# A change to a kernel

A Trainium2 kernel in raw Bass. Each change is traced through the code before it is run; then its result is given, and at the end why.

## The inputs

From the reference program:

~~~python
D_MODEL = 2048
BATCH = 1
SEQ = 256
DEPTH = 2
GRID_W = 64
CTX_LEN = 256
N_MIXERS = 2
EPS = 1e-6
GLA_HEADS = 4
GLA_KEY_DIM = D_MODEL // 2
GLA_VAL_DIM = D_MODEL
GLA_DK = GLA_KEY_DIM // GLA_HEADS
GLA_DV = GLA_VAL_DIM // GLA_HEADS
GLA_GATE_RANK = 16
GLA_GATE_NORM = 16.0
GLA_CHUNK = 64
GLA_IN_DIM = 2 * GLA_KEY_DIM + 2 * GLA_VAL_DIM
DIFF_HEAD_DIM = 128
DIFF_HEADS = D_MODEL // (2 * DIFF_HEAD_DIM)
DIFF_VAL_DIM = 2 * DIFF_HEAD_DIM
DIFF_WIDTH = DIFF_HEADS * DIFF_VAL_DIM
DIFF_IN_DIM = 4 * DIFF_WIDTH
Q_BLOCK = 128
ROPE_BASE = 10000.0
kernel_name = "hybrid_gla_diffattn_prefix_dit"
_drawn_inputs = setup_inputs
def setup_inputs(seed: int = 0) -> dict:
    key = jax.random.key(seed)
    ks = jax.random.split(key, 24)
    n_a = (DEPTH + N_MIXERS - 1) // N_MIXERS
    n_b = DEPTH // N_MIXERS
    nrm = jax.random.normal
    f32 = jnp.float32
    D = D_MODEL
    return {
        "x": nrm(ks[0], (BATCH, SEQ, D), f32),
        "c": nrm(ks[1], (BATCH, D), f32),
        "ctx": nrm(ks[2], (BATCH, CTX_LEN, D), f32),
        "c_ctx": nrm(ks[3], (D,), f32),
        "norm_w": 1.0 + 0.02 * nrm(ks[4], (DEPTH, D), f32),
        "ada_w": nrm(ks[5], (DEPTH, D, 3 * D), f32) * D ** -0.5,
        "ada_b": 0.02 * nrm(ks[6], (DEPTH, 3 * D), f32),
        "gla_w_in": nrm(ks[7], (n_a, D, GLA_IN_DIM), f32) * D ** -0.5,
        "gla_gate_a1": nrm(ks[8], (n_a, 2, D, GLA_GATE_RANK), f32) * D ** -0.5,
        "gla_gate_a2": nrm(ks[9], (n_a, 2, GLA_GATE_RANK, GLA_KEY_DIM), f32) * GLA_GATE_RANK ** -0.5,
        "gla_gate_b": 0.1 * nrm(ks[10], (n_a, 2, GLA_KEY_DIM), f32),
        "gla_gn_w": 1.0 + 0.02 * nrm(ks[11], (n_a, GLA_DV), f32),
        "gla_w_out": nrm(ks[12], (n_a, GLA_VAL_DIM, D), f32) * GLA_VAL_DIM ** -0.5,
        "diff_w_in": nrm(ks[13], (n_b, D, DIFF_IN_DIM), f32) * D ** -0.5,
        "diff_qn_w": 1.0 + 0.02 * nrm(ks[14], (n_b, 2, DIFF_HEAD_DIM), f32),
        "diff_kn_w": 1.0 + 0.02 * nrm(ks[15], (n_b, 2, DIFF_HEAD_DIM), f32),
        "diff_lam": 0.1 * nrm(ks[16], (n_b, 4, DIFF_HEAD_DIM), f32),
        "diff_subln_w": 1.0 + 0.02 * nrm(ks[17], (n_b, DIFF_VAL_DIM), f32),
        "diff_w_out": nrm(ks[18], (n_b, DIFF_WIDTH, D), f32) * DIFF_WIDTH ** -0.5,
    }
def setup_inputs(seed=0):
    import zlib
    import numpy as np
    out = dict(_drawn_inputs(seed))
    spreads = {}
    factors = {'norm_w': 3.164,
     'gla_gn_w': 5.721,
     'diff_qn_w': 8.0,
     'diff_kn_w': 8.0,
     'diff_subln_w': 8.0}
    for name, (base, spread) in spreads.items():
        noise = np.random.default_rng([zlib.crc32(name.encode()), seed]).standard_normal(out[name].shape)
        drawn = base * np.exp(spread * noise) if base else spread * noise
        out[name] = __import__('jax').numpy.asarray(drawn.astype(out[name].dtype))
    for name, factor in factors.items():
        out[name] = (out[name] * factor).astype(out[name].dtype)
    return out
~~~

## The kernel

This version passes the check below. Parts that the changes do not touch are left out, as marked.

~~~python
import math
from contextlib import ExitStack
import numpy as np
import concourse.bass as bass
from concourse import mybir
F32 = mybir.dt.float32
F32R = mybir.dt.float32r
I32 = mybir.dt.int32
ACT = mybir.ActivationFunctionType
ALU = mybir.AluOpType
AX = mybir.AxisListType
P = 128
D = 2048
NT = 4
TOK = NT * P
X0, X1, C0, C1 = range(NT)
NK = D // P
CW = 512
PAIRS = NK // 2
RING = 4
EPS = 1e-6
GRID_W = 64
ROPE_BASE = 10000.0
G_HEADS, G_DK, G_DV, G_RANK = 4, 256, 512, 16
# ... lines 25 to 33 left out
HALF_COLS = D // 2
HALVES = 8
WEIGHS = HALVES * NK
GATE0, SHIFT1, SCALE1, GATE1 = range(4)
def weigh_places():
    at_ = []
    for h in range(G_HEADS):
        c = 3 * h
        if h > 0:
            at_ += [(c, 5, 1 if h < 3 else 2), (c, 6, 1), (c, 7, 1), (c + 1, 0, 1), (c + 1, 1, 1)]
        at_ += [(c + 1, 3, 1), (c + 1, 7, 2), (c + 2, 0, 1), (c + 2, 1, 1), (c + 2, 3, 1)]
        if h < G_HEADS - 1:
            at_ += [(c + 2, 6, 2 if h < 2 else 1), (c + 3, 0, 1)]
            at_ += [(c + 3, 1, 1)] if h < 2 else []
            at_ += [(c + 3, 3, 3)]
        if h == 0:
            at_ += [(c + 3, 4, 2), (c + 3, 5, 1)]
    at_ += [(OUT0, 3, 4), (OUT0, 5, 2), (OUT0, 6, 1), (OUT0, 7, 2), (OUT0 + 1, 0, 1), (OUT0 + 1, 1, 1)]
    for c in (OUT0 + 1, OUT0 + 2):
        at_ += [(c, 3, 1), (c, 4, 2), (c, 5, 2), (c, 6, 2), (c, 7, 2), (c + 1, 0, 1), (c + 1, 1, 1)]
    at_ += [(OUT0 + 3, 3, 1), (OUT0 + 3, 4, 2), (OUT0 + 3, 5, 1)]
    for h in range(1, A_HEADS - 1):
        c = DIFF + 2 * h
        at_ += [(c, 1, 1), (c, 7, 2), (c + 1, 0, 2), (c + 1, 1, 1)]
    return at_
def weigh_table():
    table = []
    for c, p, n in weigh_places():
        at_ = c * PAIRS + p
        for _ in range(n):
            m = len(table)
            if m < WEIGHS and not (m and m % NK == 0 and at_ < table[-1] + 2) and (m < 6 * NK or c > DIFF):
                table.append(at_)
    assert len(table) == WEIGHS and table[6 * NK - 1] <= (OUT0 + 3) * PAIRS + 6
    return table
WEIGH_AT = weigh_table()
SUM_AT = [WEIGH_AT[NK * i + NK - 1] - 2 for i in range(HALVES)]
SUM_OUT = [n + 4 for n in SUM_AT]
COLUMNS_AT = {SUM_AT[3] + 4: 1, SUM_AT[5] + 2: 2}
# ... lines 73 to 75 left out
GROUPS = ((0, 4, 0, 8), (4, 4, 8, 16), (8, 4, 16, 24), (12, 2, 24, 28), (14, 2, 28, 32))
# ... lines 77 to 86 left out
def quad_landed(n):
    slot, _ = startup_slot(n)
    return 16 * sum(8 // GROUPS[group_of(m)][1] for m in range(n + 1) if startup_slot(m)[0] == slot)
# ... lines 90 to 92 left out
def landed(c, p):
    return 16 * (2 * sum(pieces(i) for i in range(c)) + pieces(c) * (p // RING + 1))
# ... lines 95 to 106 left out
    return DIFF + h + 1 + h // 2
BANKS1 = DIFF + 3 * A_HEADS // 2
V_C, V_CCTX, V_NORM, V_GATEB, V_GN, V_LAM, V_SUB, V_ROWS = 0, 16, 32, 64, 80, 84, 88, 90
class Steps:
    def __init__(self, eng, sem):
        self.eng, self.sem, self.n = eng, sem, 0
    def step(self, ins):
        ins.then_inc(self.sem, 1)
        self.n += 1
    def wait(self):
        self.eng.wait_ge(self.sem, self.n)
def build(nc, io, out):
    with ExitStack() as ctx:
        def sb(name, shape, dt=F32):
            return ctx.enter_context(nc.sbuf_tensor(name, shape, dt))
        def sem(name):
            return ctx.enter_context(nc.semaphore(name))
        hi = sb("acts_hi", [P, NK, TOK], F32R)
        lo = sb("acts_lo", [P, NK, TOK], F32R)
        w_hi = sb("w_hi", [P, RING, 2, CW], F32R)
        w_lo = sb("w_lo", [P, RING, 2, CW], F32R)
        a1 = sb("a1", [P, NK + 1, 2, 2, G_RANK], F32R)
        raw = sb("w_raw", [P, RING, 2, CW])
        ada_w = sb("ada_w", [P, 2, 4, CW])
        ada_rows = sb("ada_rows", [P, CW])
        gate_sums = sb("gate_sums", [P, CW])
        u_at = -(-nc.sbuf_base // 32) * 32
        u = sb("u", [P, NT, D])
        work_at = -(-nc.sbuf_base // 32) * 32
        work = sb("work", [P, 10752])
        ident = sb("ident_sb", [P, P])
        ones = sb("ones", [P, P])
# ... lines 139 to 146 stand in the diff
        sel = sb("sel_sb", [P, 12 + 33])
        mod = sb("mod", [P, 4, NK, 2])
        d1m = sb("d1m", [P, NT, P])
        d2m = sb("d2m", [P, NT, P])
        g_tot = sb("g_tot", [P, NT])
        stat = sb("stat", [P, 4, 8])
        x1_sq = sb("x1_sq", [P, NT, 4])
        smx = sb("softmax_stat", [P, 4, 4])
        lam = sb("lam", [P, 8])
        def view(at, *shape):
            n = int(np.prod(shape))
            v = work[:, at:at + n]
            if len(shape) == 1:
                return v
            names = "abcd"[:len(shape)]
            kw = {names[i]: shape[i] for i in range(1, len(shape))}
            return v.rearrange(f"p ({' '.join(names)}) -> p {' '.join(names)}", **kw)
        xT = view(0, NK, TOK)
        a1_raw = work[0:2 * NK, NT * D:NT * D + P * G_RANK].rearrange("e (p r) -> e p r", r=G_RANK)
        raw_quads = raw[:].rearrange("p r j n -> p (r j) n")
        u_quads = u[:].rearrange("p t (j n) -> p t j n", n=CW)
        quad_slot = [ada_w[:, 0], ada_w[:, 1], raw_quads[:, 4:8]] + [u_quads[:, t] for t in range(NT)]
        quad_slot.append(raw_quads[:, 0:4])
        vec1 = view(10240, P)
        vec2 = view(10368, P)
        lam_pr = view(10496, 2)
        qkT = view(0, 4, TOK)
        v_sb = view(2048, NT, CW)
        bcum = view(4096, 4, TOK)
        silu_g = view(4096, NT, CW)
        t0 = 6144
        ln_t = view(t0, 4, TOK)
        qh = view(t0, TOK)
        kb = view(t0 + 512, TOK)
        q2 = view(t0 + 1024, TOK)
        k2 = view(t0 + 1536, TOK)
# ... lines 183 to 193 left out
        x1T = view(0, NK, TOK)
        gate_row = view(NK * TOK, 2, CW)
# ... lines 196 to 200 left out
        kT_hi = nc.alloc_sbuf_tensor_at("kT_hi", [P, 2, TOK], F32R, offset=work_at + 4 * 5888)
        qT_hi = nc.alloc_sbuf_tensor_at("qT_hi", [P, 2, 2 * P], F32R, offset=work_at + 4 * 6912)
        kT_lo = a1[:].rearrange("p k d a r -> p (k d a r)")[:, 0:2 * TOK].rearrange("p (m t) -> p m t", m=2)
# ... lines 204 to 220 left out
        bank = [ctx.enter_context(nc.psum_tensor(f"bank{i}", [P, CW], F32)) for i in range(8)]
        def x1_bank(k):
            return bank[(4, 5, 6, 4)[k % 4] if k < 12 else (4, 5, 7, 4)[k % 4]]
        vec_in, const_in, a1_in, a2_in = (sem(n) for n in ("vec_in", "const_in", "a1_in", "a2_in"))
# ... lines 225 to 240 left out
        half_sum, half_out = sem("half_sum"), sem("half_out")
# ... lines 242 to 257 left out
        def moved(k):
            if k in ACT_TILES:
                return xT_act, ACT_TILES.index(k) + 1
            return xT_dve, k + 1 - sum(i < k for i in ACT_TILES)
# ... lines 262 to 265 left out
        a1_hi_ok, a1_ok, z_ok, zT_ok = (sem(n) for n in ("a1_hi_ok", "a1_ok", "z_ok", "zT_ok"))
        logit_ok = sem("logit_ok")
        logit_out = sem("logit_out")
# ... lines 269 to 277 left out
        u_ok = sem("u_ok")
# ... lines 279 to 305 left out
        def _(sp):
# ... lines 307 to 309 left out
            def startup_quad(n):
# ... lines 311 to 313 left out
                elif 7 <= n < 11:
                    sp.wait_ge(xt_ok, NK)
                elif 11 <= n < 13:
                    sp.wait_ge(ada_used, n - 6)
                elif n >= 13:
                    sp.wait_ge(ada_used, n - 5)
                first, count, begin, _ = GROUPS[group_of(n)]
                i, cols = n - begin, slice(first * P, (first + count) * P)
# ... lines 322 to 325 left out
            def modulation_tile(m):
# ... lines 327 to 332 left out
                first = part * D + i % 2 * HALF_COLS
                sp.dma_start(ada_tile[:, m % 2], io["ada_w"][layer][k * P:(k + 1) * P, first:first + HALF_COLS])\
# ... lines 335 to 352 left out
            def load_pair(c, p, parts):
                moves = parts(p)
                sp.wait_ge(w_split, c * PAIRS + (p + 1))
                for dst, src in moves:
                    sp.dma_start(dst, src).then_inc(raw_in[p % RING], 16)
            def side_by_side(w, first, second):
                n = CW // 2
                def parts(p):
                    slot = raw[:, p % RING]
                    return [(slot[:, :, n:CW], w[:, 2 * p:2 * p + 2, bass.ds(second, n)]),
                            (slot[:, :, 0:n], w[:, 2 * p:2 * p + 2, bass.ds(first, n)])]
                return parts
            def one_range(w, first):
                def parts(p):
                    return [(raw[:, p % RING], w[:, 2 * p:2 * p + 2, bass.ds(first, CW)])]
                return parts
            def load_chunk(c, parts, following):
                for p in range(PAIRS):
                    if p < RING:
                        if c > 0:
                            load_pair(c, p + RING, parts)
                    elif following is not None:
                        load_pair(c + 1, p - RING, following)
                    for m in range(WEIGHS):
                        if c * PAIRS + p == (6 if m < 2 else WEIGH_AT[m - 2]):
                            modulation_tile(m)
            wg = io["gla_w_in"][0].rearrange("(k p) n -> p k n", p=P)
            wo = io["gla_w_out"][0].rearrange("(k p) n -> p k n", p=P)
            wd = io["diff_w_in"][0].rearrange("(k p) n -> p k n", p=P)
            w1 = io["diff_w_out"][0].rearrange("(k p) n -> p k n", p=P)
            key0, val0, gate0 = 1024, 2048, 4096
            def q_and_k(h):
                return side_by_side(wg, h * G_DK, h * G_DK + key0)
            def gla_head(h, following):
                if h > 0:
                    sp.wait_ge(logit_ok, h * 4)
# ... lines 389 to 396 stand in the diff
                v, g = one_range(wg, h * G_DV + val0), one_range(wg, h * G_DV + gate0)
                load_chunk(c, q_and_k(h), v)
                load_chunk(c + 1, v, g)
                load_chunk(c + 2, g, following)
            def out0(j, following):
                load_chunk(j + OUT0, one_range(wo, j * CW), following)
            def k_and_v(h):
                return side_by_side(wd, h * A_DV + D, h * A_DV + 2 * D)
            def attention_head(h, following):
                c = h * 2 + DIFF
                q_and_g = side_by_side(wd, h * A_DV, h * A_DV + 3 * D)
                load_chunk(c, k_and_v(h), q_and_g)
                load_chunk(c + 1, q_and_g, following)
            def first_chunk(g):
                first, count, begin, end = GROUPS[g]
                split_at = end if count == 2 else end - 1 if g == 0 else end - 2
                for n in range(begin, split_at):
                    startup_quad(n)
                if g < 2:
                    sp.wait_ge(ada_used, 4 if g == 0 else 7)
                load_pair(0, first // 2, q_and_k(0))
                if count == 4:
                    for n in range(split_at, end):
                        startup_quad(n)
                    load_pair(0, first // 2 + 1, q_and_k(0))
            for g in range(STARTS):
                first_chunk(g)
            gla_head(0, q_and_k(1))
            for h in range(1, G_HEADS - 1):
                gla_head(h, q_and_k(h + 1))
            gla_head(G_HEADS - 1, one_range(wo, 0))
            for j in range(0, 3):
# ... lines 429 to 434 left out
            def out1(i):
                def parts(p):
                    j, kp = out1_pair(i * PAIRS + p)
# ... lines 438 to 451 left out
        def _(act):
# ... lines 453 to 455 left out
            def split(c, p):
                act.wait_ge(raw_in[p % RING], landed(c, p))
                act.wait_ge(pair_done, c * PAIRS + (p + 1))
                act.activation(w_hi[:, p % RING], raw[:, p % RING], ACT.Copy).then_inc(w_hi_ok, 1)
                for i in BY_ACT:
                    if SUM_OUT[i] == c * PAIRS + p:
# ... lines 462 to 486 left out
            act.dma_start(work[0:2 * NK, NT * D:NT * D + P * G_RANK],
# ... lines 488 to 494 left out
            def group_rows(g):
# ... lines 496 to 499 left out
                act.activation(ada_rows[:, 0:count * P], bank[6 + g % 2][:, 0:count * P], ACT.Copy).then_inc(row_ok, 1)
            def first_highs(g):
                first, count, _, _ = GROUPS[g]
                for k in range(first, first + count):
                    act.wait_ge(hf_ok, k + 1)
                    act.activation(hi[:, k, :], xT[:, k], ACT.Copy).then_inc(hi_ok, 1)
            def half_rows(i):
# ... lines 507 to 509 left out
                act.activation(ada_rows[:], bank[7][:], ACT.Copy).then_inc(half_out, 1)
            rsqrt(1, NT)
            for k in ACT_TILES:
                act.wait_ge(xt_ok, k + 1)
                act.activation(xT[:, k], bank[k % 6][:], ACT.Copy).then_inc(xT_act, 1)
# ... lines 515 to 517 left out
            act.activation(a1[:, NK].rearrange("p d a r -> p (d a r)"), ones[:, 0:4 * G_RANK], ACT.Copy)
            act.activation(a1[:, 0:NK, :, 0],
                           bank[5][:].rearrange("p (r d k) -> p k d r", r=G_RANK, d=2), ACT.Copy).then_inc(a1_hi_ok, 1)
            for g, (first, count, _, _) in enumerate(GROUPS):
                if count == 4:
                    split(0, first // 2)
                group_rows(g)
                first_highs(g)
                split(0, (first + count) // 2 - 1)
            def decays(h, n):
                b = bcum[:, n, :]
                act.wait_ge(d_ok, h * 4 + (n + 1))
                st.step(act.activation(k2, q2, ACT.Exp, scale=-1.0 / G_NORM))
                act.activation(qh, b, ACT.Exp, scale=1.0 / G_NORM)
                act.activation(kb, kb, ACT.Exp, scale=-1.0 / G_NORM)
                act.activation(q1, q1, ACT.Exp, scale=1.0 / G_NORM)
                act.activation(k1, k1, ACT.Exp, scale=-1.0 / G_NORM)
                last = 0 if n < 2 else P - 1
                act.activation(g_tot[:], b.rearrange("p (t s) -> p t s", s=P)[:, :, last], ACT.Exp,
                               scale=1.0 / G_NORM)
                st.wait()
                act.activation(q2, q2, ACT.Exp, scale=1.0 / G_NORM).then_inc(e_ok, 1)
            def head_columns_out(h):
                for i in range(4):
                    act.wait_ge(ut0_t, 4 * h + i + 1)
                    act.activation(uT0[:, h, i], bank[4 + i % 3][:], ACT.Copy,
                                   scale=cols1[:, V_GN + i:V_GN + i + 1]).then_inc(uT0_ok, 1)
            def high_out0(p):
                for k in (2 * p, 2 * p + 1):
                    act.wait_ge(uT0_ok, k + 1)
                    act.wait_ge(pair_done, (OUT0 - 1) * PAIRS + (p + 1 + RING))
                    act.activation(hi[:, k, :], uT0[:, k // 4, k % 4], ACT.Copy).then_inc(hi_ok, 1)
            def high_last(i):
                act.wait_ge(ut0_t, 12 + i + 1)
                act.activation(hi[:, 12 + i, :], bank[4 + i % 3][:], ACT.Copy,
                               scale=cols1[:, V_GN + i:V_GN + i + 1]).then_inc(hi_ok, 1)
            def gla_head(h, first):
                c = h * 3
                if not first:
                    splits(c, range(4, 8))
                splits(c + 1, range(0, 1))
# ... lines 559 to 564 stand in the diff
                    st.wait()
                    st.step(act.activation(ln_t[:, n], ln_t[:, n], ACT.Exp, scale=-1.0))
                    st.wait()
                    act.activation(ln_t[:, n], ln_t[:, n], ACT.Ln, bias=1.0).then_inc(ln_ok, 1)
                splits(c + 1, range(4, 6))
                decays(h, 0)
                splits(c + 1, range(6, 8))
                splits(c + 2, range(0, 2))
                decays(h, 1)
                splits(c + 2, range(2, 3))
                for t in range(NT):
                    if t == NT - 1:
                        act.wait_ge(pair_done, c * PAIRS + (2 * PAIRS + RING))
                    else:
                        act.wait_ge(acc_ok, h * 9 + (3 + t + 1))
                    act.activation(v_sb[:, t], bank[t][:], ACT.Copy).then_inc(freed[t], 1)
                splits(c + 2, range(3, 5))
                decays(h, 2)
                for t in range(NT):
                    act.wait_ge(freed[t], c + 2)
                act.activation(v_hi, v_sb, ACT.Copy).then_inc(v_hi_ok, 1)
                for p in range(5, 8):
                    split(c + 2, p)
                    if h == G_HEADS - 1:
                        high_out0(p - 5)
                decays(h, 3)
                for p in range(0, 4):
                    if p == 3:
                        for b in range(3):
                            act.wait_ge(at_ok, 3 * h + b + 1)
                            act.activation(at_hi[:, b], at[:, b], ACT.Copy).then_inc(at_hi_ok, 1)
                    split(c + 3, p)
                    if h == G_HEADS - 1 and p < 3:
                        high_out0(p + 3)
                for t in range(NT):
                    if t == NT - 1:
                        act.wait_ge(pair_done, c * PAIRS + (3 * PAIRS + RING))
# ... lines 602 to 620 left out
            def gates_out(layer, conds):
                for cond in range(conds):
                    for j in range(4):
                        row = sum_row(j, cond)
                        act.dma_start(gate_dram[layer, cond:cond + 1, j * CW:(j + 1) * CW], gate_sums[row:row + 1, :])\
# ... lines 626 to 634 left out
            act.wait_ge(half_out, 2)
# ... lines 636 to 648 left out
            def x1_columns_out(ks):
                for k in ks:
                    act.wait_ge(x1t_t, k + 1)
                    act.activation(x1T[:, k], x1_bank(k)[:], ACT.Copy).then_inc(x1T_ok, 1)
            def high1(k):
                act.wait_ge(x1s_ok, k + 1)
                for m in range(2):
                    x = slice(m * 2 * P, (m + 1) * 2 * P)
                    last = act.activation(hi[:, k, x], x1T[:, k, x], ACT.Identity, bias=mod[:, 2, k, m:m + 1])
# ... lines 658 to 675 left out
            for k in range(NK):
# ... lines 677 to 679 left out
                elif k == 4:
# ... lines 681 to 683 left out
            def softmax(h, parts=range(4)):
                for i in parts:
                    act.wait_ge(max_ok, h * 4 + (i + 1))
                    act.activation(probs[:, i // 2, i % 2], bank[4 + i][:], ACT.Exp, bias=smx[:, 0, i:i + 1],
                                   scale=A_D ** -0.5, accum_out=smx[:, 1, i:i + 1]).then_inc(p_ok, 1)
            BATCH = G_HEADS + 2
            def keys_high(h):
                for m in range(2):
                    act.wait_ge(kt_t, h * 2 + (m + 1))
                    act.activation(kT_hi[:, m], bank[4 + m][:], ACT.Copy).then_inc(kT_hi_ok, 1)
            def queries_high(h):
                act.wait_ge(qt_t, h + 1)
                act.activation(qT_hi[:].rearrange("p m n -> p (m n)"), bank[6][:], ACT.Copy).then_inc(qT_hi_ok, 1)
            def high_out1(p):
                for k in (2 * p, 2 * p + 1):
                    if p < 7:
                        act.wait_ge(u1T_ok, p + 1)
                        act.wait_ge(pair_done, (OUT1 - 1) * PAIRS + (p + 1 + RING))
                    else:
                        act.wait_ge(u1T_ok, A_HEADS)
                    act.activation(hi[:, k, 0:2 * P], uT1[:, k], ACT.Copy).then_inc(hi_ok, 1)
# ... lines 705 to 741 left out
            for h in range(1, A_HEADS):
                attention_head(h, True)
                if h == A_HEADS - 2:
                    act.wait_ge(half_out, HALVES)
# ... lines 746 to 778 left out
        def _(pe):
            def startup_quads(from_, to):
                for n in range(from_, to):
# ... lines 782 to 788 left out
                    elif i == 0 and g >= 2:
                        pe.wait_ge(ada_taken, g - 1)
                    quad = quad_slot[slot] if count == 4 else quad_slot[slot].rearrange("p j (a n) -> p (j a) n", a=2)
                    for k in range(per):
                        for m in range(2):
                            row = 32 * (2 * (k % 2) + m)
                            last = pe.matmul(bank[6 + g % 2][row:row + 32, 0:count * P], silu_p[:, per * i + k, :],
# ... lines 796 to 804 left out
            def half_sums(i):
                pe.wait_ge(weighed, NK * (i + 1))
                pe.wait_ge(half_out, i)
                pe.wait_ge(u_ok, NT * min(SUM_AT[i] // PAIRS // 3, G_HEADS))
# ... lines 809 to 812 left out
                for m in range(2 if i < 2 * GATE1 else 1):
                    for b in range(2):
                        row = 32 * (2 * m + b)
                        last = pe.matmul(bank[7][row:row + 32, :], sel[:, 13 - i % 2:45 - i % 2],
# ... lines 817 to 819 left out
            def column_sum(sums):
                pe.wait_ge(half_out, 2 * sums + 2)
                pe.wait_ge(u_ok, NT * G_HEADS)
# ... lines 823 to 826 left out
            def background(c, p):
                at_ = c * PAIRS + p
                for i in range(HALVES):
                    if SUM_AT[i] == at_:
                        half_sums(i)
                if at_ in COLUMNS_AT:
                    column_sum(COLUMNS_AT[at_])
            ALL = tuple((t, t) for t in range(NT))
            def project_pair(c, p, tiles, rows_stationary, frees=None, acts=None, halves=range(2)):
                pe.wait_ge(w_split, c * PAIRS + (p + 1 + RING))
                for j in halves:
# ... lines 838 to 840 left out
                    for t, b in tiles:
                        if k == 0 and frees is not None:
                            pe.wait_ge(freed[b], frees(b))
                        x = slice(t * P, (t + 1) * P)
# ... lines 845 to 855 left out
            def project(c, frees, rows_stationary, tiles=ALL, acts=None, after=None):
                for p in range(PAIRS):
# ... lines 858 to 867 left out
                pe.matmul(bank[7][:, 0:2], ones[:], lam_pr, start=True, stop=True).then_inc(lam_t, 1)
            def inverse_rms_row():
                pe.wait_ge(rs_diag, 1)
                pe.wait_ge(*moved(10))
                pe.matmul(bank[4][:], ones[:], ada_rows[:], start=True, stop=True).then_inc(rs_row_t, 1)
            def row_transposes(k0):
                for k in range(k0, k0 + 4):
                    if k > 5:
                        pe.wait_ge(*moved(k - 6))
                    for t in range(NT):
                        last = pe.transpose(bank[k % 6][:, t * P:(t + 1) * P], u[:, t, k * P:(k + 1) * P], ident[:])
                    last.then_inc(xt_ok, 1)
            def gate_weight_transposes():
                pe.wait_ge(a1_in, 16)
                pe.wait_ge(*moved(11))
                for r in range(G_RANK):
                    last = pe.transpose(bank[5][:, r * 2 * NK:(r + 1) * 2 * NK], a1_raw[:, :, r],
                                        ident[0:2 * NK, 0:2 * NK])
                last.then_inc(a1_t, 1)
            def first_pair(p, halves=range(2)):
                if p == 0:
                    pe.wait_ge(*moved(NK - 1))
                    pe.wait_ge(*moved(NK - 2))
                project_pair(0, p, ALL, False, acts=0, halves=halves)
            def gate_columns(ks):
                if ks[0] == 0:
                    pe.wait_ge(a1_ok, 1)
                    pe.wait_ge(xr_ok, NK)
                columns = a1[:].rearrange("p k d a r -> p (k d a r)")
                for k in ks:
                    w = columns[:, k * 4 * G_RANK:k * 4 * G_RANK + P]
                    pe.matmul(bank[4][:], w, hi[:, k, :], start=(k == 0), stop=False)
# ... lines 900 to 906 stand in the diff
            pe.wait_ge(cols_ok, 2)
            row_transposes(4)
            pe.wait_ge(silu_ok, 2)
            pe.wait_ge(const_in, CONSTS)
            startup_quads(0, 1)
            row_transposes(8)
            startup_quads(1, 2)
            row_transposes(12)
            startup_quads(2, 4)
            lambda_sums()
            inverse_rms_row()
            startup_quads(4, 5)
            gate_weight_transposes()
            startup_quads(5, 8)
            startup_sum(0)
            startup_quads(8, 9)
            first_pair(0)
            startup_quads(9, 13)
            first_pair(1)
            gate_columns(range(0, 4))
            startup_quads(13, 17)
            startup_sum(1)
            startup_quads(17, 18)
            first_pair(2)
            startup_quads(18, 21)
            first_pair(3)
            gate_columns(range(4, 8))
            startup_quads(21, 25)
            startup_sum(2)
            startup_quads(25, 26)
            first_pair(4)
            startup_quads(26, 28)
            first_pair(5, range(1))
            startup_sum(3)
            first_pair(5, range(1, 2))
            gate_columns(range(8, 12))
            startup_quads(28, QUADS)
            first_pair(6, range(1))
            startup_sum(4)
            first_pair(6, range(1, 2))
            gate_columns(range(12, 14))
# ... lines 948 to 963 stand in the diff
            def tok(v, t, n=P, at_=0):
                return v[:, t * P + at_:t * P + at_ + n]
            def unit_scores(h, n):
                pe.wait_ge(til_ok, h * 4 + (n + 1))
                if n == 0:
                    pe.wait_ge(half_out, sum(at_ < (3 * h + 1) * PAIRS + 5 for at_ in SUM_AT))
                back, first = n < 2, n == 0
                score(bank[4][:, 0:256], tok(kb, C0), qB if back else qA, first)
                score(bank[5][:, 0:256], tok(kb, C1), qA if back else qB, first)
                if back:
                    score(bank[6][:, 256:384], tok(kb, X1), tok(qh, X0), first)
                    score(bank[5][:, 256:384], tok(kb, C1), tok(qh, C0))
                else:
                    score(bank[6][:, 128:256], tok(kb, X0), tok(qh, X1))
                    score(bank[4][:, 384:512], tok(kb, C0), tok(qh, C1))
                for t in range(NT):
                    b, at_ = DIAG[t]
                    low, high = slice(0, HALF), slice(HALF, P)
                    if back:
                        score(bank[b][high, at_:at_ + HALF], k1[:, t], q1[:, t])
                        col = 256 + t * HALF
                        clears = first and t == 0
                        score(bank[7][low, col:col + HALF], tok(k2, t, HALF), tok(q2, t, HALF), clears)
                        last = score(bank[7][high, col:col + HALF], tok(k2, t, HALF, HALF), tok(q2, t, HALF, HALF),
                                     clears)
                    else:
                        score(bank[b][low, at_ + HALF:at_ + P], k1[:, t], q1[:, t])
                        score(bank[b][low, at_:at_ + HALF], tok(k2, t, HALF), tok(q2, t, HALF))
                        last = score(bank[b][high, at_ + HALF:at_ + P], tok(k2, t, HALF, HALF),
                                     tok(q2, t, HALF, HALF))
                last.then_inc(unit_done, 1)
            READ = {X0: ((C0, 0, 0), (C1, 1, 0), (X0, 2, 0), (X1, 2, 256)),
# ... lines 996 to 998 left out
            def head_outputs(h):
                pe.wait_ge(v_split, h + 1)
                pe.wait_ge(d2_ok, h + 1)
                pe.wait_ge(half_out, sum(at_ < (3 * h + 3) * PAIRS for at_ in SUM_AT))
# ... lines 1003 to 1011 left out
            def head_transposes(h, tiles=range(4)):
                pe.wait_ge(u_ok, NT * (h + 1))
# ... lines 1014 to 1037 left out
            def between_out0(p):
                if p == 3:
                    pe.wait_ge(u_ok, NT * G_HEADS)
                    head_transposes(G_HEADS - 1, range(3))
                elif p == 4:
# ... lines 1043 to 1056 left out
            def later_out0(j):
                c = OUT0 + j
                def after(p):
                    if p == 3:
                        x1_transposes(range(4 * j - 4, 4 * j - 1))
                    elif p == 4:
# ... lines 1063 to 1083 left out
            def attention_scores(h):
                pe.wait_ge(qT_ok, h + 1)
                pe.wait_ge(kT_ok, h * 2 + 2)
                pe.wait_ge(half_out, sum(at_ < (DIFF + 2 * h + 2) * PAIRS + 2 for at_ in SUM_AT))
# ... lines 1088 to 1093 left out
            def weight_transposes(h):
                pe.wait_ge(a_ok, h * 2 + 2)
                for b in range(2):
                    for kt in (2 * b, 2 * b + 1):
                        for t in range(2):
                            at_ = (kt % 2) * 256 + t * P
                            last = pe.transpose(bank[4 + b][:, at_:at_ + P], probs[:, t, 0, kt * P:(kt + 1) * P], ident[:])
# ... lines 1101 to 1108 left out
            def output_transposes(h):
                pe.wait_ge(u_ok, NT * G_HEADS + 2 * h + 2)
# ... lines 1111 to 1128 left out
            def output_pair(s):
                j, kp = out1_pair(s)
                c, p = OUT1 + s // PAIRS, s % PAIRS
                pe.wait_ge(w_split, c * PAIRS + (p + 1 + RING))
                for e in range(2):
# ... lines 1134 to 1136 left out
                    for t in range(2):
# ... lines 1138 to 1140 left out
                        x = slice(t * P, (t + 1) * P)
# ... lines 1142 to 1148 left out
            for s in range(4 * PAIRS):
# ... lines 1150 to 1153 left out
        def _(dve):
            st = Steps(dve, dve_step)
            def complete(n, c, t, tiles=NT):
                if t == tiles - 1:
                    dve.wait_ge(pair_done, c * PAIRS + (PAIRS + RING))
                else:
                    dve.wait_ge(acc_ok, n + (t + 1))
            def low(c, p):
                dve.wait_ge(w_hi_ok, c * PAIRS + (p + 1))
                dve.tensor_tensor(w_lo[:, p % RING], raw[:, p % RING], w_hi[:, p % RING].bitcast(F32), ALU.subtract)\
                    .then_inc(w_split, 1)
                at_ = c * PAIRS + p
                for i in range(HALVES):
                    if SUM_OUT[i] == at_ and i not in BY_ACT:
                        add_half(i)
                for m in range(WEIGHS):
                    if WEIGH_AT[m] == at_:
                        weigh(m)
            def weigh(m):
# ... lines 1173 to 1175 left out
                elif k == 0:
# ... lines 1177 to 1180 left out
                for cond in range(2 if i < 2 * GATE1 else 1):
# ... lines 1182 to 1184 left out
                    else:
                        last = dve.scalar_tensor_tensor(acc, ada_tile[:, m % 2], by, acc, ALU.mult, ALU.add)
                last.then_inc(weighed, 1)
            def add_half(i):
                dve.wait_ge(half_sum, i + 1)
                if 2 * SHIFT1 <= i < 2 * GATE1:
                    dve.wait_ge(half_out, i)
                    dve.tensor_tensor(ada_rows[:], ada_rows[:], bank[7][:], ALU.add).then_inc(half_out, 1)
                else:
                    dve.wait_ge(gate_b_in, 8 * 16 * (1 if i < 2 else 2))
                    rows = slice(0, P if i < 2 else P // 2)
                    dve.tensor_tensor(gate_sums[rows], gate_sums[rows], bank[7][rows], ALU.add).then_inc(half_out, 1)
# ... lines 1197 to 1199 left out
            def newton(width, done=None):
# ... lines 1201 to 1205 left out
                st.step(dve.tensor_scalar(s, s, -0.5, 1.5, ALU.mult, ALU.add))
# ... lines 1207 to 1214 left out
            def mean_squares(width, count):
                dve.tensor_scalar(stat[:, 1, 0:width], stat[:, 0, 0:width], 1.0 / count, EPS, ALU.mult, ALU.add)\
# ... lines 1217 to 1230 left out
            def take_group(g):
                first, count, _, _ = GROUPS[g]
                dve.wait_ge(mod_sum, g + 1)
                tiles = slice(first, first + count)
                dve.tensor_tensor(mod[:, 0:2, tiles],
                                  bank[6 + g % 2][:, 0:4 * count].rearrange("p (n s m) -> p s n m", s=2, m=2),
                                  cols2[:, 0:2 * NK].rearrange("p (s k) -> p s k", s=2)[:, :, tiles].unsqueeze(3)
                                  .broadcast_to([P, 2, count, 2]), ALU.add).then_inc(ada_taken, 1)
            def take_columns(sums, s):
                dve.wait_ge(mod_sum, STARTS + sums)
                dve.tensor_tensor(mod[:, s - 1].rearrange("p (j n) m -> p j n m", j=4),
                                  bank[7][:, 0:32].rearrange("p (n j m) -> p j n m", j=4, m=2),
                                  cols2[:, s * NK:(s + 1) * NK].rearrange("p (j n) -> p j n", j=4).unsqueeze(3)
                                  .broadcast_to([P, 4, 4, 2]), ALU.add).then_inc(ada_taken, 1)
            def scale_columns(layer, taken):
# ... lines 1246 to 1248 left out
                st.step(dve.scalar_tensor_tensor(s, s, 1.0, w, ALU.add, ALU.mult))
                st.wait()
            def modulated(layer):
                def emit(k, dst, src):
                    for m in range(2):
                        x = slice(m * 2 * P, (m + 1) * 2 * P)
                        last = dve.tensor_scalar(dst[:, x], src[:, x], mod[:, 2 * layer + 1, k, m:m + 1],
                                                 mod[:, 2 * layer, k, m:m + 1], ALU.mult, ALU.add)
# ... lines 1257 to 1265 left out
            def first_group(g):
                first, count, _, _ = GROUPS[g]
                last = first + count - 1
                if count == 4:
                    low(0, first // 2)
                take_group(g)
                dve.wait_ge(ada_taken, g + 1)
                s = mod[:, 1, first:last + 1]
                w = cols1[:, V_NORM + first:V_NORM + last + 1].unsqueeze(2).broadcast_to([P, count, 2])
                st.step(dve.scalar_tensor_tensor(s, s, 1.0, w, ALU.add, ALU.mult))
                st.wait()
                emit = modulated(0)
                for k in range(first, last + 1):
                    dve.wait_ge(xr_ok, k + 1)
                    emit(k, xT[:, k], xT[:, k]).then_inc(hf_ok, 1)
                    if k > first:
# ... lines 1282 to 1300 left out
            st.step(dve.tensor_scalar(lam[:, 3:4], lam[:, 2:3], LAMBDA_INIT, None, ALU.add))
            dve.wait_ge(a1_hi_ok, 1)
            dve.tensor_tensor(a1[:, 0:NK, :, 1],
                              bank[5][:].rearrange("p (r d k) -> p k d r", r=G_RANK, d=2),
# ... lines 1305 to 1311 left out
            def unit_tildes(h, n, between):
                back = n < 2
                b = bcum[:, n, :]
                b64, b128 = tokens(b, HALF), tokens(b, P)
                mid, split_at, tot = (HALF // 2, HALF, 0) if back else (HALF // 2 - 1, HALF - 1, P - 1)
                near, far = (slice(0, HALF), slice(HALF, P)) if back else (slice(HALF, P), slice(0, HALF))
# ... lines 1318 to 1331 left out
                dve.tensor_tensor(q1, q1, tokens(q, P)[:, :, near], ALU.mult)
                dve.tensor_tensor(k1, k1, tokens(k, P)[:, :, far], ALU.mult)
                st.wait()
                one, two, between = (X1, X0, C0) if back else (X0, X1, C1)
                dve.tensor_copy(qB[:, one * P:(one + 1) * P], qh[:, one * P:(one + 1) * P])
                st.step(dve.tensor_scalar(qB[:, two * P:(two + 1) * P], qh[:, two * P:(two + 1) * P],
                                          g_tot[:, one:one + 1], None, ALU.mult))
                st.wait()
                dve.tensor_scalar(qA, qB, g_tot[:, between:between + 1], None, ALU.mult).then_inc(til_ok, 1)
            DIAG = {X0: (2, 0), X1: (2, 384), C0: (0, 256), C1: (1, 384)}
            def value_lows(h):
                dve.wait_ge(v_hi_ok, h + 1)
                dve.tensor_tensor(v_lo[:], v_sb, v_hi.bitcast(F32), ALU.subtract).then_inc(v_split, 1)
            def low_out0(p):
                for k in (2 * p, 2 * p + 1):
                    dve.wait_ge(hi_ok, NK + k + 1)
                    dve.tensor_tensor(lo[:, k, :], uT0[:, k // 4, k % 4], hi[:, k, :].bitcast(F32), ALU.subtract)\
                        .then_inc(acts_ok, 1)
            def low_last(i):
                dve.wait_ge(hi_ok, NK + 12 + i + 1)
                dve.scalar_tensor_tensor(lo[:, 12 + i, :], bank[4 + i % 3][:], cols1[:, V_GN + i:V_GN + i + 1],
                                         hi[:, 12 + i, :].bitcast(F32), ALU.mult, ALU.subtract).then_inc(acts_ok, 1)
            def gla_head(h, first):
                c = h * 3
                if not first:
                    lows(c, range(4, 8))
                lows(c + 1, range(0, 3))
                for t in range(NT):
                    complete(h * 9, c, t)
                    if t < 2:
                        dve.tensor_scalar(qkT[:, t], bank[t][:], G_DK ** -0.5, None, ALU.mult).then_inc(freed[t], 1)
                    else:
# ... lines 1364 to 1377 stand in the diff
                    st.wait()
                    for t in range(NT):
                        src, dst = ln_t[:, n, t * P:(t + 1) * P], bcum[:, n, t * P:(t + 1) * P]
                        if n < 2:
                            src, dst = src[:, ::-1], dst[:, ::-1]
                        last = dve.tensor_tensor_scan(dst, ones[:], src, 0.0, ALU.mult, ALU.add)
                    if n == 1:
                        low(c + 1, 3)
                st.step(last)
                st.wait()
                unit_tildes(h, 0, (c + 1, range(4, 6)))
                lows(c + 1, range(6, 8))
                lows(c + 2, range(0, 2))
                unit_tildes(h, 1, (c + 2, ()))
                lows(c + 2, range(2, 4))
                unit_tildes(h, 2, (c + 2, range(4, 5)))
                d2 = bank[7][:, 256:512].rearrange("p (t s) -> p t s", s=HALF)
                for half in range(2):
                    r = slice(half * HALF, (half + 1) * HALF)
                    last = dve.copy_predicated(d2m[r, :, r], mask2[r].unsqueeze(1).broadcast_to([HALF, NT, HALF]), d2[r])
                last.then_inc(d2_ok, 1)
                if h < G_HEADS - 1:
                    lows(c + 2, range(5, 7))
                    unit_tildes(h, 3, (c + 2, range(7, 8)))
                    value_lows(h)
                    lows(c + 3, range(0, 3))
                else:
                    low(c + 2, 5)
                    low_out0(0)
                    low(c + 2, 6)
                    unit_tildes(h, 3, (c + 2, range(7, 8)))
# ... lines 1409 to 1424 left out
                for t in (C0, C1, X0, X1):
                    b, col = DIAG[t]
                    last = dve.tensor_tensor(at[:, b, col:col + P], d1m[:, t, :], d2m[:, t, :], ALU.add)
# ... lines 1428 to 1435 left out
                for t in range(NT):
                    dve.scalar_tensor_tensor(o_sb[:, t], bank[4 + t][:], stat[:, 2, t:t + 1],
                                             silu_g[:, t], ALU.mult, ALU.mult).then_inc(u_ok, 1)
# ... lines 1439 to 1448 left out
            def after_layer0(j):
# ... lines 1450 to 1462 left out
                for t in range(NT):
                    x1 = u[:, t, bass.ds(j * CW, CW)]
                    dve.wait_ge(freed[t], c + 1)
                    dve.tensor_tensor(x1, y_part[:, t], x1, ALU.add).then_inc(x1_ok, 1)
# ... lines 1467 to 1472 left out
            st.step(dve.tensor_reduce(stat[:, 0, 0:NT], x1_sq[:], AX.X, ALU.add))
# ... lines 1474 to 1477 left out
            def scaled1(k):
                dve.wait_ge(x1T_ok, k + 1)
                for m in range(2):
                    x = slice(m * 2 * P, (m + 1) * 2 * P)
# ... lines 1482 to 1484 left out
            def remainder1(k):
                dve.wait_ge(hi_ok, 2 * NK + k + 1)
                for m in range(2):
                    x = slice(m * 2 * P, (m + 1) * 2 * P)
                    last = dve.scalar_tensor_tensor(lo[:, k, x], x1T[:, k, x], mod[:, 2, k, m:m + 1],
                                                    hi[:, k, x].bitcast(F32), ALU.add, ALU.subtract)
# ... lines 1491 to 1516 left out
            def rotate(n, tmp, i, normed_into, between):
# ... lines 1518 to 1522 left out
                return dve.tensor_tensor(normed_into, a, b, ALU.add)
            def squares(dst, src, groups):
                st.step(dve.tensor_tensor(dst, src, src, ALU.mult))
                st.wait()
                st.step(dve.tensor_reduce(stat[:, 0, 0:groups],
                                          flat(dst).rearrange("p (g d) -> p g d", g=groups), AX.X, ALU.add))
# ... lines 1529 to 1623 left out
            def gated(h):
# ... lines 1625 to 1630 left out
                for t in range(2):
                    dve.scalar_tensor_tensor(o1[:, t], o1[:, t], stat[:, 2, t:t + 1], silu_ag[:, t], ALU.mult, ALU.mult)\
                        .then_inc(u_ok, 1)
# ... lines 1634 to 1680 left out
            def result(j):
                if j >= 2:
                    dve.wait_ge(y_out[j % 2], 32)
                for t in range(2):
# ... lines 1685 to 1687 left out
                    else:
                        dve.wait_ge(pair_done, OUT1 * PAIRS + (OUT1_DONE[j] + RING))
                    dve.tensor_tensor(y, bank[b][:], gate1[:, j * CW:(j + 1) * CW], ALU.mult).then_inc(freed[b], 1)
                    dve.wait_ge(freed[b], BANKS1 + j // 2 + 1)
                    dve.tensor_tensor(y, y, u[:, t, j * CW:(j + 1) * CW], ALU.add).then_inc(y_ok, 1)
# ... lines 1693 to 1705 left out
def constants():
    n = 2 * P
    row = np.repeat(np.arange(n // GRID_W), GRID_W).astype(np.float32)
# ... lines 1709 to 1711 left out
    ang = np.concatenate([row[:, None] * freq] * 2 + [col[:, None] * freq] * 2, axis=1)
    sign = np.tile(np.repeat(np.float32([-1, 1]), A_D // 4), 2)
    j, i = np.arange(P)[:, None], np.arange(P)[None, :]
    part, row = np.arange(P) // 32, np.arange(P)[:, None] % 32
    two = row == np.arange(4)[None, :] % 2
    j_of, m_of = np.arange(8)[None, :] // 2, np.arange(8)[None, :] % 2
    return {
# ... lines 1719 to 1721 left out
        "sel": np.concatenate([two * (part[:, None] % 2 == np.arange(4)[None, :] // 2),
                               (part[:, None] == 2 * m_of + j_of % 2) * (row == j_of // 2),
# ... lines 1724 to 1739 left out
~~~

## The check

Each version is built for the chip and then run in the instruction-level simulator with its race detector on. The run must end, and the outputs must be finite and agree with the reference within bounds. A version can fail by a data race, a semaphore race, a deadlock, NaN or inf, wrong values, a read of memory that it has not written, or a refusal by the build. The simulator fills memory that was never written with NaN and refuses most reads of bytes that still belong to an earlier tile.

## Change 1, to the kernel above

~~~diff
--- before.py
+++ after.py
@@ -139,8 +139,8 @@
         mask1 = sb("mask1_sb", [P, P], I32)
         mask2 = sb("mask2_sb", [P, HALF], I32)
         zT_at = -(-nc.sbuf_base // 32) * 32
-        zT = sb("gate_zT", [4 * G_RANK, TOK])
-        a2 = sb("gate_a2", [4 * G_RANK, G_DK])
+        zT = sb("gate_zT", [P, TOK])
+        a2 = sb("gate_a2", [P, G_DK])
         cols1 = sb("cols1", [P, V_ROWS])
         cols2 = sb("cols2", [P, 96])
         silu_p = sb("silu_p", [P, NK, 32])
@@ -389,8 +389,8 @@
                 else:
                     sp.wait_ge(const_in, CONSTS)
                     gate_biases(0)
-                for row in range(0, 4 * G_RANK, G_RANK):
-                    dr = row // (2 * G_RANK)
+                for row in range(0, P, G_RANK):
+                    dr = row // (2 * G_RANK) % 2
                     sp.dma_start(a2[row:row + G_RANK],
                                  io["gla_gate_a2"][0, dr][:, bass.ds(h * G_DK, G_DK)]).then_inc(a2_in, 16)
                 c = h * 3
@@ -559,6 +559,9 @@
                 if not first:
                     head_columns_out(h - 1)
                 splits(c + 1, range(1, 4))
+                if first:
+                    act.wait_ge(z_ok, 1)
+                    act.activation(zT[4 * G_RANK:P], bank[4][0:4 * G_RANK, :], ACT.Copy).then_inc(zT_ok, 1)
                 for n in range(4):
                     act.wait_ge(logit_out, h * 4 + (n + 1))
                     st.step(act.activation(ln_t[:, n], bcum[:, n], ACT.Abs))
@@ -900,7 +903,7 @@
                     last = pe.matmul(bank[4][:], w, lo[:, k, :], start=False, stop=(k == NK - 1))
                 if ks[-1] == NK - 1:
                     last.then_inc(z_ok, 1)
-                    pe.wait_ge(zT_ok, 1)
+                    pe.wait_ge(zT_ok, 2)
             for t in range(NT):
                 pe.wait_ge(x_in[t], 16)
             row_transposes(0)
@@ -948,16 +951,15 @@
             first_pair(7)
             gate_columns(range(14, 16))
             def gate_logits(h):
-                pe.wait_ge(a2_in, h * 64 + 64)
+                pe.wait_ge(a2_in, h * 128 + 128)
                 pe.wait_ge(uT0_ok, 4 * h)
-                for n in (0, 2, 1, 3):
-                    rows = slice(2 * G_RANK, 4 * G_RANK) if n < 2 else slice(0, 2 * G_RANK)
-                    if n == 3:
-                        pe.wait_ge(logit_out, h * 4 + 1)
-                    elif n == 0:
-                        pe.wait_ge(u_ok, h * NT)
-                    pe.matmul(bank[4 + n % 3][:], a2[rows, (n % 2) * P:(n % 2 + 1) * P], zT[rows],
-                              start=True, stop=True).then_inc(logit_ok, 1)
+                pe.wait_ge(half_out, sum(at_ < (3 * h + 1) * PAIRS for at_ in SUM_AT))
+                pe.wait_ge(u_ok, h * NT)
+                for n in range(4):
+                    first = 2 * G_RANK * (2 * (n % 2) + 1 - n // 2)
+                    rows = slice(first, first + 2 * G_RANK)
+                    pe.matmul(bank[4 + n][:], a2[rows, (n % 2) * P:(n % 2 + 1) * P], zT[rows],
+                              start=True, stop=True, tile_position=(first, 0)).then_inc(logit_ok, 1)
             def score(out_, k_part, q_part, start=False):
                 return pe.matmul(out_, k_part, q_part, start=start, stop=True, skip_group_check=True)
             DIAG = {X0: (6, 0), X1: (6, 384), C0: (4, 256), C1: (5, 384)}
@@ -1364,14 +1366,14 @@
                         dve.tensor_copy(qkT[:, t], bank[t][:]).then_inc(freed[t], 1)
                 if first:
                     dve.wait_ge(z_ok, 1)
-                    dve.tensor_copy(zT[:], bank[4][0:4 * G_RANK, :]).then_inc(zT_ok, 1)
+                    dve.tensor_copy(zT[0:4 * G_RANK], bank[4][0:4 * G_RANK, :]).then_inc(zT_ok, 1)
                 else:
                     dve.wait_ge(u_ok, h * NT)
                 for n in range(4):
-                    dve.wait_ge(logit_ok, h * 4 + (1, 3, 3, 4)[n])
+                    dve.wait_ge(logit_ok, h * 4 + (n + 1))
                     dr = 1 if n < 2 else 0
                     bias = cols1[:, bass.ds(h * 2 + (V_GATEB + 8 * dr + n % 2), 1)]
-                    dve.tensor_scalar(bcum[:, n], bank[4 + n % 3][:], bias, None, ALU.add).then_inc(logit_out, 1)
+                    dve.tensor_scalar(bcum[:, n], bank[4 + n][:], bias, None, ALU.add).then_inc(logit_out, 1)
                 for n in range(4):
                     dve.wait_ge(ln_ok, h * 4 + (n + 1))
                     st.step(dve.scalar_tensor_tensor(ln_t[:, n], bcum[:, n], 0.0, ln_t[:, n], ALU.min, ALU.subtract))
~~~

### Trace

1. Hunks in order.
- Allocation: `zT` and `a2` grow from 64 to 128 partitions. Row lengths are unchanged.
- SP `gla_head`: eight DMAs into `a2` per head instead of four, with `dr = row // 32 % 2`, on `a2_in`.
- ACT `gla_head`: for the first head, a new copy `bank[4][0:64]` into `zT[64:128]`, waiting on `z_ok` and incrementing `zT_ok`.
- PE `gate_columns`: waits `zT_ok >= 2`.
- PE `gate_logits`: `a2_in` target `h*128+128`, a new `half_out` wait, n in order 0..3, banks `4+n`, `tile_position=(first, 0)`. The `logit_out` wait is removed.
- DVE: the copy writes `zT[0:64]`. The logit loop waits `logit_ok >= 4h+n+1` and reads `bank[4+n]`.

2. Space. An allocation reserves its bytes on all 128 partitions whatever its partition count, so `zT` (2048 B) and `a2` (1024 B) take the same space as before.

3. `a2` loads. Rows 0,16 give dr 0; rows 32,48 give dr 1; rows 64,80 give dr 0; rows 96,112 give dr 1. Eight DMAs of 16 make 128 per head, so the waits are 128 (h=0), 256 and 512 (h=3). Can the next head's DMAs fill the count early? SP waits `logit_ok >= h*4` before them, and those increments follow PE's `a2_in` wait for the previous head. The same wait orders the overwrite of `a2` after PE's reads.

4. Row choice. `first = 32*(2*(n%2) + 1 - n//2)`: n=0 gives 32, n=1 gives 96, n=2 gives 0, n=3 gives 64. For n<2 the rows must hold direction 1: `a2[32:64]` and `a2[96:128]` are dr 1. `zT[96:128]` is `bank[4][32:64]`, the same data as `zT[32:64]`. For n≥2, `zT[64:96]` copies `bank[4][0:32]`, matching dr 0 in `a2[64:96]`. The values agree with the old mapping. Both operands start at partition `first`, which equals the row tile position. Each row tile writes its own bank (4, 5, 6, 7), so no two row tiles share one.

5. Who writes `zT` before PE reads it? DVE writes rows 0:64 and ACT writes rows 64:128, each incrementing `zT_ok` once. PE waits for 2, which needs both increments, so the count is unambiguous. The same wait holds back the logit matmul n=0 that overwrites `bank[4]`. The ACT copy moves 64 partitions from start 0 to start 64; the Trainium skill does not say whether the build limits such a shift.

6. Can the new ACT copy be reached? PE blocks at `zT_ok >= 2` right after `first_pair(7)` and `gate_columns(range(14, 16))`. ACT arrives at the copy only after `splits(1, range(0,1))` and `splits(1, range(1,4))`. `split(c, p)` waits `pair_done >= c*8 + p + 1`, so split(1,3) needs 12. PE's wait `w_split >= c*8+p+1+RING` and DVE's `complete` wait `pair_done >= c*8 + PAIRS + RING` indicate that both counters carry an offset of RING=4; the line that sets the offset is left out. With that offset, finishing chunk 0 gives 8+4 = 12, and `first_pair(7)` precedes the block, so 12 is reached.

7. The raw data for split(1,3). SP's `load_pair(1, 3)` waits `w_split >= 8+4 = 12`, which is the offset 4 plus all eight lows of chunk 0. `first_pair(7)` itself needed `w_split >= 7+1+4 = 12`, so this is met. SP gets there through `gla_head(0)`, its `a2` DMAs and `load_chunk(0, ...)`. At p=6 that call issues `modulation_tile(0)` and `modulation_tile(1)` before `load_pair(1, 3)`; their waits are left out. DVE reaches its own copy after `lows(1, range(0,3))` and `complete(0,0,t)`, none of which needs PE beyond chunk 0. No cycle shows in the printed lines.

8. The two readers of `bank[4]`. DVE: `dve.wait_ge(z_ok, 1)`, then `tensor_copy(zT[0:64], bank[4][0:64, :])`. ACT: `act.wait_ge(z_ok, 1)`, then `activation(zT[64:128], bank[4][0:64, :])`. Both read the same bank, quadrants 0 and 1, and all 512 columns. Is either ordered after the other?
- ACT before its copy waits on `raw_in`, on `pair_done` (from PE) and on `z_ok`. `raw_in` for (1,3) depends on `w_split` 12, raised by low(0,7), which comes before DVE's copy. None of these follows the DVE copy.
- DVE before its copy waits on `w_hi_ok` up to 11 (split(1,2)), `acc_ok`, `pair_done` and `z_ok`. ACT's copy comes after split(1,3), so none of these follows it.
- Neither engine waits on `zT_ok`.
Both are released by the same `z_ok` increment. The Trainium skill, "PSUM — Partial Sum Buffer", states that a ScalarE read and a VectorE read of one bank and quadrant at the same time collide, reads against reads included, with an error status and wrong data. This is an unordered pair on one PSUM bank, and nothing orders it on any schedule.

9. Bank 7, now written by logit n=3. Its earlier users are the following.
- `take_group(1)` and `take_group(3)` read it during startup. DVE runs them before its `zT` copy, so `zT_ok` covers them for head 0.
- `half_sums` uses it; the new wait covers the halves with `SUM_AT < (3h+1)*8`.
- The `o_sb` reads of the previous head are covered by `u_ok >= h*NT`.
Afterwards, `unit_scores` writes bank 7 only after `til_ok`, which DVE raises after its logit reads. A `half_sums(i)` landing between logit n=3 and DVE's read would be a second race, since its printed waits are only on `weighed`, `half_out` and `u_ok`. SUM_AT[0]: the h=0 places give 11, 15×2, 16, 17, 19, 22×2, 24, 25, 27×3, 28×2, 29, so the sixteenth entry is 29 and SUM_AT[0] = 27, in chunk 3. For h=1 the threshold is 32, so that half is counted. The call site of `gate_logits` is left out, so later heads cannot be placed exactly.

10. DVE logit loop. n=0 waits `logit_ok >= 1` and reads bank 4 while PE writes banks 5 to 7, which are different banks. Matmuls complete in program order on TensorE, so count n+1 means matmul n is done. The removed `logit_out` wait guarded the reuse of bank 4 by n=3, and that reuse is gone.

11. Weighing. Counts, row mapping and liveness close in steps 3 to 7. The fault is step 8: ACT and DVE read `bank[4][0:64]` with no order between them, early in head 0. The forecast is failure by a PSUM bank conflict. A refusal of the partition-shifted ACT copy or of `tile_position=(96, 0)` would come earlier, but no printed line shows one. A pass would need the detector to ignore two reads of one bank.

Verdict before the run: it fails with a data race (chance of passing: 17 in 100).

### Result

The version failed with a data race.

~~~text
PsumBankConflict: PSUM bank conflict (core 0): Activation READ(bank4) and the earlier DVE READ(bank4) both use PSUM bank 4, partitions 0-31, and nothing orders them: the earlier instruction is DVE instruction #115 and engine Activation is only synchronized with DVE instructions through #107.
Prior Instruction I-11127 : DVE TensorCopy wait:S[z_ok]>=1 out=[dt.float32@gate_zT_set:[[512, 64], [1, 512]]] in=[dt.float32@bank4_set:[[512, 64], [1, 512]]]  update:S[zT_ok]++1
Current Instruction I-1355 : ACT Activation wait:S[z_ok]>=1 out=[dt.float32@gate_zT_set+32768:[[512, 64], [1, 512]]] in=[dt.float32@bank4_set:[[512, 64], [1, 512]], 0, 1, 0] func=ActivationFunctionType.Copy  update:S[zT_ok]++1
~~~

## Trying a fix

Step 8 found this pair: DVE instruction #115 and the Activation Copy read bank4 after the same S[z_ok]>=1, while Activation is synchronized with DVE only through #107. ACT must wait for the DVE copy's `zT_ok` increment, which also implies `z_ok`.

~~~diff
--- before.py
+++ after.py
@@ -561,5 +561,5 @@
                 splits(c + 1, range(1, 4))
                 if first:
-                    act.wait_ge(z_ok, 1)
+                    act.wait_ge(zT_ok, 1)
                     act.activation(zT[4 * G_RANK:P], bank[4][0:4 * G_RANK, :], ACT.Copy).then_inc(zT_ok, 1)
                 for n in range(4):
~~~

Only the DVE copy can raise `zT_ok` to 1; ACT's increment follows its own wait, so the count is unambiguous and PE's wait for 2 covers both copies. DVE needs nothing later than split(1, 2) from ACT, so no cycle appears. The halves at 27, 49 and 73 fall before the logit chunks at 32, 56 and 80. Left-out users of bank 7 or of the space at `zT_at` remain the risk. Chance of passing: 85 in 100.

The patched version passed the check.

The run confirms that the two reads of `bank4` are now ordered and that no later fault shows in the simulator; the patched version was not run on a chip. The patch cures the fault. It gives up only the overlap of the two copies; DVE could wait for ACT's copy instead, but that order was not run. The forecast's placing of the logits at 32, 56 and 80 is a guess, because the call site of `gate_logits` is left out.

## Why change 1 failed

The rule comes from the Trainium skill, "PSUM — Partial Sum Buffer": two engines on one bank and 32-partition quadrant at once collide, a read against a read included. In the kernel before the change the DVE copy was the only reader of that result. A chip would be harmed whenever the two reads overlap: that page reports status 1004 and mostly wrong data for colliding readers.

The trace in hindsight. Step 8 decided it, and it holds. Two lists elsewhere fall short. Step 3 leaves out the `a2_in` wait of 384 for h=2. Step 9 gives the earlier users of bank 7 as if complete, yet the printed code also has the `lambda_sums` matmul, ACT's `group_rows` read and DVE's `d2` read there; the three semaphores it names for `half_sums` are those of the printed waits, since lines 809 to 812 are left out. None of this touches the verdict. Steps 6 and 7 inferred the offset of `RING` in `pair_done` and `w_split` from waits, with its source left out; step 7 also lacked the waits of `modulation_tile`. The message shows that the build accepted the partition-shifted ACT copy and `tile_position`, and that the run reached the copy. Step 9 raised a possible race of `half_sums` on bank 7 and left it open because the call site of `gate_logits` is left out; the patched version keeps those waits and banks, and the detector reported nothing there.

To carry over. When a change gives a second engine an access, read or write, to a PSUM bank and quadrant that another engine uses, check that one access is ordered after the other's completion, directly or through a chain of waits; a shared wait on the producer's semaphore does not order them.
